# A change to a kernel

A Trainium2 kernel in raw Bass. Each change is traced through the code before it is run; then its result is given, and at the end why.

## The inputs

From the reference program:

~~~python
D_MODEL = 1024
BATCH = 1
SEQ = 512
DEPTH = 2
HEAD_DIM = 64
A_WIDTH = D_MODEL // 2
A_HEADS = A_WIDTH // HEAD_DIM
CHUNK = 128
B_WIDTH = D_MODEL // 2
CONV_WIDTH = 31
IN_WIDTH = 2 * A_WIDTH + 2 * B_WIDTH
ATTN_HEADS = D_MODEL // HEAD_DIM
DILATED_PATTERNS = ((128, 1), (512, 4), (2048, 16))
BLOCK = 128
ROPE_THETA = 10000.0
D_FF = 2816
FFN_CONV_WIDTH = 3
EPS = 1e-6
NEG = -1e30
NSA_Q_HEADS = 6
NSA_KV_HEADS = 2
NSA_HPG = NSA_Q_HEADS // NSA_KV_HEADS
NSA_WIDTH = NSA_Q_HEADS * HEAD_DIM
N_BRANCH = 3
NSA_KV_COLS = N_BRANCH * 2 * NSA_KV_HEADS * HEAD_DIM
CMP_BLOCK = 32
CMP_STRIDE = 16
CMP_HIDDEN = 64
SEL_BLOCK = 64
SEL_TOP_N = 16
WINDOW = 512
FORCE_SCORE = 1.0e4
GLA_HEADS = 6
GLA_DK = 32
GLA_DV = 64
GLA_WIDTH = GLA_HEADS * GLA_DV
GLA_GATE_RANK = 16
GLA_GATE_NORM = 16.0
GLA_CHUNK = 64
POOL_WINDOWS = (2, 4, 8, 16)
POOL_GROUPS = 4
POOL_GROUP = 64
POOL_WIDTH = POOL_GROUPS * POOL_GROUP
MIX_WIDTH = NSA_WIDTH + GLA_WIDTH + POOL_WIDTH
D_FF_2 = 4 * D_MODEL
def setup_inputs(seed=0):
    out = dict(first_inputs(seed))
    for name, value in second_inputs(seed + 1).items():
        if name != "x":
            out[name + "_2"] = value
    return out
def setup_inputs(seed=0):
    import zlib
    import numpy as np
    out = dict(_drawn_inputs(seed))
    spreads = {}
    factors = {'even_norm_g': 2.928,
     'even_b_in': 2.966,
     'even_v_ln_g': 8.0,
     'even_v_ln_b': 8.0,
     'even_b_s': 5.792,
     'even_conv_ln_g': 4.707,
     'even_conv_ln_b': 5.315,
     'odd_norm_g': 8.0,
     'ffn_norm_g': 2.909,
     'ffn_conv_b': 2.888,
     'cmp_pos_2': 22.687,
     'gla_b_gate_2': 8.0,
     'gla_norm_g_2': 23.32,
     'pool_scale_2': 22.406,
     'cmp_w1_2': 2.687}
    for name, (base, spread) in spreads.items():
        noise = np.random.default_rng([zlib.crc32(name.encode()), seed]).standard_normal(out[name].shape)
        drawn = base * np.exp(spread * noise) if base else spread * noise
        out[name] = jnp.asarray(drawn.astype(out[name].dtype))
    for name, factor in factors.items():
        out[name] = (out[name] * factor).astype(out[name].dtype)
    return out
~~~

## The kernel

This version passes the check below. Parts that the changes do not touch are left out, as marked.

~~~python
from contextlib import ExitStack
import numpy as np
import concourse.bass as bass
from concourse import mybir
F32 = mybir.dt.float32
F32R = mybir.dt.float32r
I32 = mybir.dt.int32
ALU = mybir.AluOpType
ACT = mybir.ActivationFunctionType
AX = mybir.AxisListType
P = 128
T = 512
TT = T // P
D = 1024
DC = D // P
X_PARTS = 4
HALF = D // 2
HC = HALF // P
TAPS = 31
# ... lines 20 to 32 left out
GLA_CHUNK = 64
GLA_CHUNKS = T // GLA_CHUNK
DEPTH2 = 2
# ... lines 36 to 38 left out
ALPHA = float((2 * DEPTH2) ** 0.25)
# ... lines 40 to 44 left out
RANK = 16
# ... lines 46 to 48 left out
GATE_ROW = 32
# ... lines 50 to 62 left out
OUTS = {"even": (E_OUT, 4, 4), "f0": (F_DOWN[0], 0, FC), "odd": (O_OUT, 0, PAIRS), "f1": (F_DOWN[1], 0, FC)}
for _l in range(DEPTH2):
# ... lines 65 to 80 left out
for _l in range(DEPTH2):
    VECS += [(f"gla_norm_g{_l}", 3), (f"pool_scale{_l}", 2), (f"ln1_g{_l}", DC), (f"ln1_b{_l}", DC),
             (f"ln2_g{_l}", DC), (f"ln2_b{_l}", DC)]
VEC_AT = {}
VEC_COLS = 0
for _n, _w in VECS:
# ... lines 87 to 93 stand in the diff
TAB_AT = {}
TAB_COLS = 0
for _n, _w in TABLES:
    TAB_AT[_n] = (TAB_COLS, _w)
    TAB_COLS += _w
TAB_EVEN = TAB_AT["swap2"][0]
# ... lines 100 to 105 left out
LAYER_NORMS = [f"ln{a}_{l}" for l in range(DEPTH2) for a in (1, 2)]
ADD = {n: 2 * HC + 1 + i for i, n in enumerate(LAYER_NORMS)}
ORDER = (2, 3, 4, 5, 6, 7, 0, 1)
CENT = {n: 2 * HC + DC * i for i, n in enumerate(LAYER_NORMS)}
PART = {n: 1 + i for i, n in enumerate(["f0", "odd", "f1", "final"] + LAYER_NORMS)}
NORM, _at = {}, 0
for _i, (_n, _w) in enumerate([("even", DC), ("v", HC), ("conv", HC), ("f0", DC), ("odd", DC), ("f1", DC), ("final", DC)]
# ... lines 113 to 118 stand in the diff
    _at += _w
H_FILL = {n: DC * i for i, n in enumerate(
    ["even", "even_out", "f0", "odd", "f1"] + [f"{a}{l}" for l in range(DEPTH2) for a in ("in", "out", "up")])}
XR = {n: DC * i for i, n in enumerate(
    ["f0", "odd", "f1", "final"] + [f"{a}{l}" for l in range(DEPTH2) for a in ("ln1_", "half", "ln2_")])}
def z_bank(s):
    return (s + (s >= Z_OG)) % 2
def make_tables():
    t = {}
# ... lines 128 to 133 stand in the diff
    for base in (0, HD):
        for d in range(half2):
            swap2[base + half2 + d, base + d] = -1.0
            swap2[base + d, base + half2 + d] = 1.0
    t["swap2"] = swap2
    pos = np.arange(T, dtype=np.float32)
    inv = (np.float32(10000.0) ** (-np.arange(half, dtype=np.float32) / np.float32(half))).astype(np.float32)
# ... lines 141 to 143 left out
    inv2 = (np.float32(500000.0) ** (-np.arange(half2, dtype=np.float32) * np.float32(2.0) / np.float32(16))).astype(np.float32)
    ang2 = (pos[None, :] * inv2[:, None]).astype(np.float32)
    cos2, sin2 = np.ones((HD, T)), np.zeros((HD, T))
# ... lines 147 to 149 left out
    same = (i[:, None] // GLA_CHUNK) == (i[None, :] // GLA_CHUNK)
    t["cumulate"] = same & (i[:, None] <= i[None, :])
    t["gla_mask"] = same & (i[:, None] <= i[None, :])
    t["head_mean"] = ((i[:, None] // HD) == (i[None, :] // HD)) / HD
    dist = P * (3 - np.arange(T)[None, :] // P) + i[:, None] - np.arange(T)[None, :] % P
# ... lines 155 to 158 left out
    token = P * np.arange(TT)[None, :, None] + i[:, None, None]
    last = CMP_STRIDE * np.arange(N_CMP)[None, None, :] + CMP_BLOCK - 1
    t["cmp_mask"] = np.where(last <= token, 0.0, BIG).reshape(P, TT * N_CMP)
    count, window = np.zeros((P, 2, POOL_PAD)), np.zeros((P, 2))
    for g, w in enumerate((2, 4, 8, 16)):
        rows = slice(HD * (g % 2), HD * (g % 2) + HD)
        count[rows, g // 2, :] = 1.0 / np.minimum(np.arange(POOL_PAD) + 1, w)
# ... lines 166 to 168 left out
    return np.concatenate([np.asarray(t[n], np.float32).reshape(P, w) for n, w in TABLES], axis=1)
def program(nc, wstream, xt, vecs, tables, spatial_w, spatial_b, gate_w, pool_w, cmp_w1, cmp_w2, cmp_p, out):
    with ExitStack() as ctx:
        def sb(name, shape, dt=F32, scope=ctx):
            return scope.enter_context(nc.sbuf_tensor(name, shape, dt))
        def sem(name):
            return ctx.enter_context(nc.semaphore(name))
        PS = ctx.enter_context(nc.psum_tensor("PS", [P, 8, T], F32))
        TAB = sb("TAB", [P, TAB_COLS])
        sb("FILL", [P, TAB_FILL])
        X = sb("X", [P, DC, T])
# ... lines 180 to 185 left out
        RSTD = sb("RSTD", [P, T])
        STD = sb("STD", [P, T])
        VEC = sb("VEC", [P, VEC_COLS])
        WARM = sb("WARM", [P, len(NORM)])
        def vec(name, j=0):
            return VEC[:, VEC_AT[name] + j:VEC_AT[name] + j + 1]
        def tab(name):
            at, w = TAB_AT[name]
            return TAB[:, at:at + w]
        with ExitStack() as even:
            NB = sb("NB", [P, DC, T], scope=even)
            CB = sb("CB", [P, HC, PAD + T], scope=even)
# ... lines 198 to 200 left out
            V = sb("V", [P, HC, T], scope=even)
# ... lines 202 to 207 left out
            RSTDV = sb("RSTDV", [P, T], scope=even)
        TAPD = Y[:].rearrange("p a b -> p (a b)")[:, 0:TAPS * P].rearrange("p (k m) -> p k m", m=P)
        with ExitStack() as ffn:
            sb("FILLF", [P, SCOPE_FILL], scope=ffn)
            NBF = sb("NBF", [P, DC, T], scope=ffn)
# ... lines 213 to 218 left out
        with ExitStack() as odd:
# ... lines 220 to 232 left out
            PB = sb("PB", [P, 2, 1280], scope=odd)
# ... lines 234 to 237 left out
        with ExitStack() as mixer:
# ... lines 239 to 264 left out
            PU = sb("PU", [P, 2, POOL_PAD + T], scope=mixer)
# ... lines 266 to 283 left out
        def keys_high(b, e, rows=slice(0, P)):
# ... lines 285 to 290 left out
        with ExitStack() as ffn2:
            sb("FILL2", [P, SCOPE_FILL], scope=ffn2)
            NB2 = sb("NB2", [P, DC, T], scope=ffn2)
# ... lines 294 to 306 left out
        y_done = sem("y_done")
        x_ready = sem("x_ready")
        h_hi = sem("h_hi")
        h_lo = sem("h_lo")
        n_sq = sem("n_sq")
        n_part = sem("n_part")
        n_sum = sem("n_sum")
# ... lines 314 to 319 stand in the diff
        e_z = sem("e_z")
        e_sig = sem("e_sig")
        e_glu = sem("e_glu")
        e_gelu = sem("e_gelu")
        e_conv = sem("e_conv")
        e_diag = sem("e_diag")
        e_conv3 = sem("e_conv3")
# ... lines 327 to 415 left out
        ROW_AT = {3: 0, 2: 512, 0: 896, 1: 1024}
# ... lines 417 to 424 left out
        def _(sp):
            def load_x(n):
                w = DC // X_PARTS
                sp.dma_start(X[:, n * w:(n + 1) * w, :], xt[:, n * w:(n + 1) * w, :]).then_inc(x_loaded[n], 16)
# ... lines 429 to 443 left out
            for n in range(DC):
                sp.wait_ge(x_new, DC * (2 * DEPTH2 - 1) + n + 1)
                sp.dma_start(out[:, n, :], X[:, n, :]).then_inc(out_stored, 16)
            sp.wait_ge(out_stored, 16 * DC)
        @block.gpsimd
        def _(pool):
# ... lines 450 to 453 left out
            def fold(dst, src, last, ready, at):
                for n in range(1, last + 1):
                    pool.wait_ge(ready, at + n + 1)
# ... lines 457 to 459 left out
                ins.then_inc(n_part, 1)
            def fold_squares(buf, nm, last=DC - 1):
                fold(buf[:, 0, :], buf, last, n_sq, NORM[nm][0])
            def fold_x(nm):
                fold(MU[:], X, DC - 2, x_ready, XR[nm])
            pool.wait_ge(r_loaded, 32)
            fold_squares(NBF, "f0")
            fold_squares(NBO, "odd")
            fold_squares(NBF, "f1")
            fold_squares(NBF, "final", DC - 2)
            for l in range(DEPTH2):
                pool.wait_ge(tile_done, L_IN[l])
                for dst, src in ((GW, gate_w), (PW, pool_w), (W2, cmp_w2), (CP, cmp_p), (W1, cmp_w1)):
                    pool.dma_start(dst[:], src[l]).then_inc(m_loaded, 16)
                pool.memset(PU[:, :, 0:POOL_PAD], 0.0)
                pool.memset(AT[:], 0.0).then_inc(m_zero, 1)
                for n in range(2):
# ... lines 477 to 479 left out
                    src, width = PU[:, n, :], 1
                    for dst in (PA, PD) if n == 0 else (PA, PD, PA, PD):
                        first = 2 * width - 1
                        pool.tensor_tensor(dst[:, first:], src[:, first:], src[:, first - width:POOL_PAD + T - width], ALU.add)
                        pool.drain()
                        src, width = dst, 2 * width
                    for half, win in ((0, PA), (1, PD)):
                        rows = slice(half * HD, (half + 1) * HD)
                        early = tab("inv_count")[rows, n * POOL_PAD:(n + 1) * POOL_PAD]
                        pool.tensor_tensor(win[rows, 0:POOL_PAD], win[rows, POOL_PAD:2 * POOL_PAD], early, ALU.mult)
                        pool.drain()
                        pool.tensor_scalar(win[rows, 2 * POOL_PAD:], win[rows, 2 * POOL_PAD:],
                                           tab("inv_window")[rows, n:n + 1], None, ALU.mult)
# ... lines 493 to 502 left out
        def _(act):
            def split_hi(i, c, first=False):
                b = c % 2
                act.wait_ge(w_loaded[b], 16 * (i + c // 2 + 1))
                if not first:
                    act.wait_ge(tile_done, 2 * i + c - 1)
                act.activation(WH[:, b, :], RAW[:, b, :], ACT.Copy).then_inc(w_hi, 1)
            def squares(buf, src, order, ready, base):
                for q, n in enumerate(order):
                    act.wait_ge(ready, base + q + 1)
                    act.activation(buf[:, n, :], src[:, n, :], ACT.Square).then_inc(n_sq, 1)
            def bring_root(nm):
                n = NORM[nm][1]
                act.activation(WARM[:, n:n + 1], tab("ones")[:, 0:1], ACT.Sqrt)
            def root(nm, bank, width):
# ... lines 518 to 524 stand in the diff
                    act.activation(HH[:, n, :], buf[:, n, :], ACT.Copy).then_inc(h_hi, 1)
            def fill_scaled(buf, gain, waits):
                for n in range(DC):
                    act.wait_ge(*waits[n])
                    high_scaled(n, gain)
                    square(buf, n)
            def high_scaled(n, gain):
                act.activation(HH[:, n, :], X[:, n, :], ACT.Identity, scale=vec(gain, n)).then_inc(h_hi, 1)
            def square(buf, n):
                act.activation(buf[:, n, :], X[:, n, :], ACT.Square).then_inc(n_sq, 1)
            def new_x(nm, n):
                act.wait_ge(x_ready, XR[nm] + n + 1)
            split_hi(0, 0, first=True)
            act.wait_ge(c_loaded, 32)
            bring_root("even")
            fill_scaled(NB, "even_norm_g", [(x_loaded[n * X_PARTS // DC], 16) for n in range(DC)])
            split_hi(0, 1, first=True)
            root("even", 2, D)
            for j in range(HC):
# ... lines 544 to 548 left out
                act.activation(SIG[:], ZE[:, 1, :], ACT.Sigmoid, bias=vec("even_b_in", 12 + j)).then_inc(e_sig, 1)
            def gelu(s):
                j = s - 2 * HC
                act.wait_ge(e_z, s + 1)
                dst = V[:, j, :] if j < HC else U[:, j - HC, :]
                act.activation(dst, ZE[:, s % 2, :], ACT.Gelu_apprx_tanh,
                               bias=vec("even_b_in", 4 + j if j < HC else j - HC)).then_inc(e_gelu, 1)
# ... lines 556 to 558 left out
            for j in range(HC):
# ... lines 560 to 562 left out
                for k in range(*DIAG_PARTS[j:j + 2]):
                    ins = act.activation(TAPD[:, k, :], tab("identity"), ACT.Identity,
                                         scale=vec("even_conv_w", (HC - 1) * TAPS + k))
                ins.then_inc(e_diag, 1)
            squares(NB, V, range(HC), n_cent, 0)
# ... lines 568 to 571 left out
            for n in range(HC):
                act.wait_ge(n_row, ROWS["v"] + n + 1)
                act.activation(V[:, n, :], NB[:, n, :], ACT.Identity, scale=vec("even_v_ln_g", n),
                               bias=vec("even_v_ln_b", n)).then_inc(e_vaff, 1)
# ... lines 576 to 584 left out
            act.activation(CONV[:, HC - 1, :], PS[:, 7, :], ACT.Identity, bias=vec("even_conv_b", HC - 1)).then_inc(e_kept3, 1)
# ... lines 586 to 593 left out
            for n in range(HC):
                if n % 2 == 0:
                    split_hi(0, E_OUT + 2 + n // 2)
                act.wait_ge(n_row, ROWS["conv"] + n + 1)
                act.activation(Y[:, HC + n, :], NB[:, n, :], ACT.Silu, scale=vec("even_conv_ln_g", n),
                               bias=vec("even_conv_ln_b", n))
# ... lines 600 to 614 left out
            def conv_ffn(l):
# ... lines 616 to 619 left out
                def last_tap(i, b, first=False):
# ... lines 621 to 624 left out
                    act.activation(ACCS[:, b, :], ZF[:, b, :], ACT.Identity, scale=w[:, 2:3], bias=w[:, 3:4]).then_inc(f_acc, 1)
# ... lines 626 to 655 left out
            def exps(u, PB=PB, NEGMAX=NEGMAX, SUM=SUM):
                for q, i in enumerate(ROW_ORDER):
                    for e in range(2):
                        w = (i + 1) * P
                        act.wait_ge(at_max, 8 * u + 2 * q + e + 1)
                        row = PB[:, e, ROW_AT[i]:ROW_AT[i] + w]
                        act.activation(row, row, ACT.Exp, scale=-1.0, bias=NEGMAX[:, 4 * e + i:4 * e + i + 1],
                                       accum_out=SUM[:, 4 * e + i:4 * e + i + 1]).then_inc(at_exp, 1)
            def keep_pt(u, PT=PT):
                for e in range(2):
                    for part, cols in enumerate((slice(0, T), slice(T, 1280))):
                        act.wait_ge(at_pt, 4 * u + 2 * e + part + 1)
                        act.activation(PT[:, e, cols], head_banks(e)[:, cols], ACT.Copy).then_inc(at_ptc, 1)
# ... lines 669 to 740 left out
            def layer_norm(nm, fill):
# ... lines 742 to 744 left out
                bias = nm.replace("_", "_b")
                for n in range(DC):
                    act.wait_ge(n_row, ROWS[nm] + n + 1)
                    if fill is not None:
                        act.activation(HH[:, n, :], NB2[:, n, :], ACT.Identity, bias=vec(bias, n)).then_inc(h_hi, 1)
                    act.activation(X[:, n, :], NB2[:, n, :], ACT.Identity, bias=vec(bias, n)).then_inc(x_new, 1)
            def mix_layer(l):
# ... lines 752 to 786 left out
                def gate_logs():
# ... lines 788 to 793 left out
                    act.activation(LS[:], LS[:], ACT.Ln, bias=1.0).then_inc(g_soft, 1)
# ... lines 795 to 808 left out
                def inverse():
                    act.wait_ge(g_q, l + 1)
                    act.activation(GA[:], BC[:], ACT.Exp, scale=-1.0).then_inc(g_inv, 1)
# ... lines 812 to 822 left out
                def cmp_exp(jj):
                    act.wait_ge(c_sm, 2 * (NSA_PAIRS * l + jj) + 2)
                    act.activation(PC[:], PC[:], ACT.Exp, scale=-1.0).then_inc(c_x, 1)
# ... lines 826 to 847 left out
                def gla_root(n):
                    act.wait_ge(g_ms, 3 * l + n + 1)
                    act.wait_ge(g_ki, l + 1)
                    act.activation(SD[n], PS[:, 4, :], ACT.Sqrt, bias=tab("eps")[:, 0:1]).then_inc(g_sd, 1)
# ... lines 852 to 978 left out
        def _(pe):
            def project(i, c, bank=None):
                b = c % 2
                bank = b if bank is None else bank
                pe.wait_ge(w_lo, 2 * i + c + 1)
                for k in range(DC):
                    w = slice(k * P, (k + 1) * P)
                    pe.matmul(PS[:, bank, :], WH[:, b, w], HH[:, k, :], start=(k == 0), stop=False)
                    pe.matmul(PS[:, bank, :], WH[:, b, w], HL[:, k, :], start=False, stop=False)
                    last = pe.matmul(PS[:, bank, :], WL[:, b, w], HH[:, k, :], start=False, stop=(k == DC - 1))
                    if k == DC - 1:
                        last.then_inc(tile_done, 1)
            def add_rows(i, c, rh, rl, first, frees=None, order=ORDER):
                b = c % 2
                pe.wait_ge(w_lo, 2 * i + c + 1)
                for n in order if first else range(DC):
                    if frees and n in frees:
                        pe.wait_ge(*frees[n])
                    w = slice(n * P, (n + 1) * P)
                    pe.matmul(PS[:, n, :], WH[:, b, w], rh, start=first, stop=False)
# ... lines 999 to 1001 left out
            def add_chunk(name, n, bank, high, low, ks=None):
                first, rows, count = OUTS[name]
                for k in range(count) if ks is None else ks:
                    slot, at = divmod(n * count + k, DC)
                    slot += first + rows
                    b, w = slot % 2, slice(at * P, (at + 1) * P)
                    pe.wait_ge(w_lo, slot + 1)
                    rh, rl = high[:, rows + k, :], low[:, rows + k, :]
                    pe.matmul(PS[:, bank, :], WH[:, b, w], rh, start=(rows + k == 0), stop=False)
                    pe.matmul(PS[:, bank, :], WH[:, b, w], rl, start=False, stop=False)
                    last = pe.matmul(PS[:, bank, :], WL[:, b, w], rh, start=False, stop=(k == count - 1))
# ... lines 1013 to 1026 left out
            def sum_rows(buf, bank, waits, done):
                for q, (n, *wait) in enumerate(waits):
                    pe.wait_ge(*wait)
                    pe.matmul(PS[:, bank, :], tab("ones"), buf[:, n, :], start=(q == 0), stop=(q == len(waits) - 1))\
                      .then_inc(done, 1)
            def sum_squares(buf, n, bank, nm, final):
                pe.wait_ge(n_sq, NORM[nm][0] + n + 1)
                last = pe.matmul(PS[:, bank, :], tab("ones"), buf[:, n, :], start=(n == 0), stop=final)
                if final:
                    last.then_inc(n_sum, 1)
            def sum_folded(buf, nm):
                pe.wait_ge(n_part, PART[nm])
                pe.matmul(PS[:, 2, :], tab("ones"), buf[:, 0, :], start=True, stop=True).then_inc(n_sum, 1)
            def sum_last(bank, folded, buf, ready, at, nm, done):
                pe.wait_ge(n_part, PART[nm])
# ... lines 1042 to 1047 stand in the diff
                for step in range(DC + behind):
                    for b in range(tiles):
                        k = step - b * behind
                        if not 0 <= k < DC:
                            continue
                        if b and k == 0:
                            pe.wait_ge(w_lo, 2 * i + 2)
                        w = slice(k * P, (k + 1) * P)
# ... lines 1056 to 1062 left out
                    if buf and step >= behind:
                        sum_squares(buf, step - behind, 2, nm, step == DC + 1)
            pe.wait_ge(c_loaded, 32)
            first_tiles(0, H_FILL["even"], 1, NB, "even")
# ... lines 1067 to 1075 left out
                        pe.wait_ge(e_diag, DIAG_PARTS.index(k) + 1)
                    last = pe.matmul(PS[:, 7, :], TAPD[:, k, :], CB[:, HC - 1, k:k + T], start=(k == 0), stop=(k == TAPS - 1))
                    if k == TAPS - 1:
                        last.then_inc(e_conv3, 1)
            for s in range(1, 12):
                tile(s)
            taps(0)
# ... lines 1083 to 1089 stand in the diff
            for t in range(TT):
                for n in range(HC):
                    pe.wait_ge(e_vaff, n + 1)
                    last = pe.transpose(PS[:, 2 + t, n * P:(n + 1) * P], V[:, n, t * P:(t + 1) * P], tab("identity"))
                last.then_inc(e_vt, 1)
            taps(2)
            tile(15)
# ... lines 1097 to 1106 left out
            for n in range(HC):
                sum_squares(NB, n, 7, "conv", n == HC - 1)
            frees = {n: (e_y, n - 1) for n in (3, 4, 5)} | {7: (n_std, NORM["conv"][1] + 1), 0: (e_z, 16)}
# ... lines 1110 to 1119 left out
            def conv_ffn(l):
                base = F_UP[l] // 2
                first_tiles(base, H_FILL[f"f{l}"], 1)
                sum_folded(NBF, f"f{l}")
# ... lines 1124 to 1128 left out
                add_chunks(f"f{l}", MH, ML, (f_mlo, FC * l), ("odd", "final")[l])
            conv_ffn(0)
            def scores(short, full, frees):
                for i in ROW_ORDER:
                    w = (i + 1) * P
                    for e in range(2):
                        bank = 2 + 3 * e + ROW_AT[i] // T
                        if i and bank in frees:
                            pe.wait_ge(*frees[bank])
                        short(head_banks(e)[:, ROW_AT[i]:ROW_AT[i] + w], e, slice(i * P, w), slice(0, w), i > 0)
                for i in ROW_ORDER:
                    w = (i + 1) * P
                    for e in range(2):
                        last = full(head_banks(e)[:, ROW_AT[i]:ROW_AT[i] + w], e, slice(i * P, w), slice(0, w), i != 2)
# ... lines 1143 to 1163 left out
            def turn_v(j):
                pe.wait_ge(o_v, j + 1)
                for t in range(TT):
                    last = pe.transpose(PS[:, 4 + 3 * (t // 2), T // 2 + (t % 2) * P:T // 2 + (t % 2 + 1) * P],
                                        VRAW[:, t * P:(t + 1) * P], tab("identity"))
                last.then_inc(o_turn, 1)
            def pair_scores(j):
                def short(out, e, qs, ks, start):
                    own = slice(e * HD, (e + 1) * HD)
# ... lines 1173 to 1210 left out
            for t in range(TT):
                last = pe.transpose(PS[:, 1, t * P:(t + 1) * P], VRAW[:, t * P:(t + 1) * P], tab("identity"))
            last.then_inc(o_turn, 1)
            turn_p(PAIRS - 1)
            pe.wait_ge(o_vt, PAIRS)
            values(PAIRS - 1, VT)
            add_chunk("odd", 1, 1, OH, OL, heads[:5])
            pe.wait_ge(o_lo, PAIRS)
            add_chunk("odd", 0, 0, OH, OL, (PAIRS - 1,))
            add_chunk("odd", 1, 1, OH, OL, range(5, PAIRS))
# ... lines 1221 to 1231 stand in the diff
                    if s == Z_OG:
                        kept(s - 1)
                    elif s == Z_OG + 1:
                        pe.wait_ge(v_kept, 2 * l + 2)
                    elif s >= 2:
                        kept(s - 2)
# ... lines 1238 to 1242 left out
                def gate_logits():
                    kept(Z_GATE)
                    for t in range(TT):
                        last = pe.transpose(PS[:, 6, t * P:(t + 1) * P], ZT[:, Z_GATE, t * P:(t + 1) * P], tab("identity"))
# ... lines 1247 to 1252 left out
                def cumulate():
                    pe.wait_ge(g_ls, l + 1)
                    for a in range(2):
                        for t in range(TT):
                            last = pe.matmul(PS[0:GK, 4 + a, t * P:(t + 1) * P], LS[:, t, a * GK:(a + 1) * GK], tab("cumulate"),
                                             start=True, stop=True)
                    last.then_inc(g_cum, 1)
                def swap(q):
# ... lines 1261 to 1263 left out
                    pe.matmul(PS[:, SWAPS[q][1], :], tab("swap2"), ZT[:, SWAPS[q][0], :], start=True, stop=True)\
                      .then_inc(r_swap, 1)
                def hidden(kv):
                    pe.wait_ge(c_tb, 2 * l + kv + 1)
                    for t in range(CMP_BLOCK):
                        for g in range(2):
                            rows = slice(g * HD, (g + 1) * HD)
# ... lines 1271 to 1273 left out
                def turn_values(b):
                    kept((Z_VS, Z_VW)[b])
                    for t in range(TT):
                        last = pe.transpose(PS[:, (3, 1)[b], t * P:(t + 1) * P], ZT[:, (Z_VS, Z_VW)[b], t * P:(t + 1) * P],
                                            tab("identity"))
# ... lines 1279 to 1354 left out
                def within(n):
# ... lines 1356 to 1359 left out
                    for t in range(TT):
                        cols = slice(t * P, (t + 1) * P)
# ... lines 1362 to 1367 left out
                def gla_values(n):
# ... lines 1369 to 1377 left out
                    for c in range(1, GLA_CHUNKS):
                        cols = slice(c * GLA_CHUNK, (c + 1) * GLA_CHUNK)
# ... lines 1380 to 1385 left out
                def gla_squares(n):
# ... lines 1387 to 1389 left out
                    pe.matmul(PS[:, 4, :], tab("head_mean"), ZT[:, SQ[n], :], start=True, stop=True).then_inc(g_ms, 1)
# ... lines 1391 to 1493 left out
            for l in range(DEPTH2):
# ... lines 1495 to 1499 left out
        def _(dve):
# ... lines 1501 to 1504 left out
            def mean(bank, width, ready, count):
                dve.wait_ge(ready, count)
                dve.tensor_scalar(MU[:], PS[:, bank, :], 1.0 / width, None, ALU.mult)
                dve.drain()
            def centre(buf, order):
                for n in order:
                    dve.tensor_tensor(buf[:, n, :], buf[:, n, :], MU[:], ALU.subtract).then_inc(n_cent, 1)
            def spread(nm, rstd=RSTD):
# ... lines 1513 to 1522 stand in the diff
            def low(buf, n, fill):
                dve.wait_ge(h_hi, fill + n + 1)
                dve.tensor_tensor(HL[:, n, :], buf[:, n, :], HH[:, n, :].bitcast(F32), ALU.subtract).then_inc(h_lo, 1)
            def low_scaled(n, gain, fill):
                dve.wait_ge(h_hi, fill + n + 1)
                dve.scalar_tensor_tensor(HL[:, n, :], X[:, n, :], vec(gain, n), HH[:, n, :].bitcast(F32), ALU.mult,
                                         ALU.subtract).then_inc(h_lo, 1)
            def add_chunk(name, n, scale=None):
                whole, count = CHUNK[name, n]
                dve.wait_ge(tile_done if whole else y_done, count)
                if scale is None:
                    ins = dve.tensor_tensor(X[:, n, :], X[:, n, :], PS[:, BANKS[name][n], :], ALU.add)
                else:
                    ins = dve.scalar_tensor_tensor(X[:, n, :], X[:, n, :], scale, PS[:, BANKS[name][n], :], ALU.mult, ALU.add)
# ... lines 1537 to 1542 left out
            spread("even")
            def normed(s):
# ... lines 1545 to 1549 left out
                dve.tensor_tensor(ZE[:, s % 2, :], PS[:, s % 2, :], RSTD[:], ALU.mult).then_inc(e_z, 1)
            def glu(j):
# ... lines 1552 to 1554 left out
                dve.scalar_tensor_tensor(CB[:, j, PAD:], ZE[:, 0, :], vec("even_b_in", 8 + j), SIG[:], ALU.add, ALU.mult)\
                   .then_inc(e_glu, 1)
            def tap(n, k, before):
                src = CB[:, n, k:k + T]
                w = vec("even_conv_w", n * TAPS + k)
                if k == 0:
                    ins = dve.tensor_scalar(CONV[:, n, :], src, w, vec("even_conv_b", n), ALU.mult, ALU.add)
                else:
                    dve.wait_ge(e_conv, before)
                    ins = dve.scalar_tensor_tensor(CONV[:, n, :], src, w, CONV[:, n, :], ALU.mult, ALU.add)
                ins.then_inc(e_conv, 1)
            def two_chunks(first, last):
                for k in range(first, last):
                    for n in range(2):
                        tap(n, k, 2 * k + n - 1)
            def third_chunk(first, last):
                for k in range(first, last):
# ... lines 1572 to 1575 left out
            def mix_y(n):
                dve.wait_ge(e_mix, n + 1)
                dve.tensor_tensor(MIX[:, n % 2, :].rearrange("p (a b) -> p a b", a=TT),
                                  PS[:, 2 + n, :].rearrange("p (a b) -> p a b", a=TT),
                                  BS[:, n:n + 1, :].to_broadcast([P, TT, P]), ALU.add)
                dve.drain()
                dve.wait_ge(e_gelu, HC + n + 1)
                dve.tensor_tensor(Y[:, n, :], MIX[:, n % 2, :], U[:, n, :], ALU.mult).then_inc(e_y, 1)
# ... lines 1584 to 1587 left out
                    glu(s // 2)
                taps = (0, 0, 0, 0, 3, 2, 2, 2, 2, 3, 2, 3)[s]
                two_chunks(done, done + taps)
                done += taps
            two_chunks(done, done + 6)
            mean(2, HALF, n_add, HC)
            centre(V, range(HC))
# ... lines 1595 to 1603 stand in the diff
            third_chunk(0, 22)
            step(15)
            third_chunk(22, TAPS)
            dve.wait_ge(s_loaded, 32)
            mean(6, HALF, n_add, 2 * HC)
            centre(CONV, range(HC))
            mix_y(0)
# ... lines 1611 to 1617 left out
            spread("conv", RSTDV)
            for n in range(HC):
                dve.tensor_tensor(NB[:, n, :], CONV[:, n, :], RSTDV[:], ALU.mult).then_inc(n_row, 1)
# ... lines 1621 to 1634 left out
            def conv_ffn(l):
# ... lines 1636 to 1638 left out
                spread(f"f{l}")
                def normed(i, b, first=False):
                    if not first:
                        dve.wait_ge(f_conv, 2 * FC * l + 2 * i + b - 1)
                    dve.wait_ge(tile_done, 2 * (base + i) + b + 1)
                    dve.tensor_tensor(ZF[:, b, :], PS[:, b, :], RSTD[:], ALU.mult).then_inc(f_z, 1)
                def taps(i, b):
                    w = VEC[:, bass.ds(VEC_AT[cv] + 8 * i + 4 * b, 4)]
                    dve.wait_ge(f_acc, 2 * FC * l + 2 * i + b + 1)
                    for back in (1, 2):
                        acc = ACCS[:, b, back:T]
                        ins = dve.scalar_tensor_tensor(acc, ZF[:, b, 0:T - back], w[:, 2 - back:3 - back], acc, ALU.mult, ALU.add)
# ... lines 1651 to 1653 left out
                def gated(i, first=False):
                    if not first:
# ... lines 1656 to 1658 left out
                    dve.tensor_tensor(MID[:], SG[:], ACCS[:, 1, :], ALU.mult).then_inc(f_mid, 1)
# ... lines 1660 to 1689 left out
            def maxima(u, mask, PB=PB, NEGMAX=NEGMAX, SUM=SUM):
                for q, i in enumerate(ROW_ORDER):
                    for e in range(2):
                        w = (i + 1) * P
                        row = slice(ROW_AT[i], ROW_AT[i] + w)
# ... lines 1695 to 1699 left out
            def divide(u, gates=None, PB=PB, SUM=SUM, RCP=RCP):
                for e in range(2):
# ... lines 1702 to 1707 left out
                    for i in range(TT):
                        row = PB[:, e, ROW_AT[i]:ROW_AT[i] + (i + 1) * P]
# ... lines 1710 to 1712 left out
            def rope(dst, side, j, c):
                dve.wait_ge(o_raw, 2 * j + side + 1)
                dve.tensor_tensor(dst, PS[:, c % 2, :], COSR, ALU.mult).then_inc(o_cos, 1)
# ... lines 1716 to 1718 left out
            def low_q(j):
                dve.wait_ge(o_high, 2 * j + 2)
                for e in range(2):
                    own, other = slice(e * HD, (e + 1) * HD), slice((1 - e) * HD, (2 - e) * HD)
                    ins = dve.scalar_tensor_tensor(QS[other, e, :], QR[own, :], -SCORE_SCALE, QS[own, e, :].bitcast(F32),
                                                   ALU.mult, ALU.subtract)
                ins.then_inc(o_low, 1)
            def low_k(j):
                dve.wait_ge(o_high, 2 * j + 1)
                for e in range(2):
                    own = slice(e * HD, (e + 1) * HD)
                    ins = dve.tensor_tensor(KL[own, :], KR[own, :], KS[own, e, :].bitcast(F32), ALU.subtract)
                ins.then_inc(o_low, 1)
            def normed_v(m, c, b):
                dve.wait_ge(tile_done, O_QKV + 6 * m + c + 1)
                dve.tensor_tensor(VRAW[:], PS[:, b, :], RSTD[:], ALU.mult).then_inc(o_v, 1)
# ... lines 1735 to 1740 left out
            spread("odd")
            dve.tensor_tensor(COSR, tab("cos"), RSTD[:], ALU.mult)
            dve.tensor_tensor(SINR, tab("sin"), RSTD[:], ALU.mult)
# ... lines 1744 to 1774 left out
            divide(PAIRS - 1)
            heads_low(PAIRS - 1)
            for n in range(DC):
                if n:
                    split_lo(0, O_OUT + n + 1)
                add_chunk("odd", n)
# ... lines 1781 to 1787 stand in the diff
                for n in range(DC):
# ... lines 1789 to 1799 stand in the diff
                        dve.scalar_tensor_tensor(HL[:, n - 1, :], NB2[:, n - 1, :], vec(bias, n - 1), HH[:, n - 1, :].bitcast(F32),
                                                 ALU.add, ALU.subtract).then_inc(h_lo, 1)
            def mix_layer(l):
                z0 = L_IN[l]
                def lo(s):
                    split_lo(0, z0 + s)
                def kept(s):
# ... lines 1807 to 1813 left out
                def from_end():
                    dve.wait_ge(g_grow, l + 1)
                    for a in range(2):
                        bc = chunked(BC[:])[:, a]
                        ends = bc[:, :, GLA_CHUNK - 1:GLA_CHUNK].to_broadcast([GK, GLA_CHUNKS, GLA_CHUNK])
                        ins = dve.tensor_tensor(chunked(GB[:])[:, a], ends, bc, ALU.subtract)
                    ins.then_inc(g_diff, 1)
                def decay_queries():
                    kept(Z_GQ + 1)
                    q = ZT[0:GK, Z_GQ:Z_GQ + 2, :]
                    dve.scalar_tensor_tensor(q, q, GLA_DK ** -0.5, GA[:], ALU.mult, ALU.mult).then_inc(g_q, 1)
                def decay_keys():
                    kept(Z_GK + 1)
                    dve.wait_ge(g_end, l + 1)
                    dve.tensor_tensor(GB[:], ZT[0:GK, Z_GK:Z_GK + 2, :], GB[:], ALU.mult).then_inc(g_ke, 1)
                def inverse_keys():
                    dve.wait_ge(g_inv, l + 1)
                    k = ZT[0:GK, Z_GK:Z_GK + 2, :]
                    dve.tensor_tensor(k, k, GA[:], ALU.mult).then_inc(g_ki, 1)
                def turn(q):
                    dve.wait_ge(r_swap, 6 * l + q + 1)
                    z = ZT[:, SWAPS[q][0], :]
                    dve.tensor_tensor(z, z, tab("cos2"), ALU.mult)
                    dve.tensor_tensor(MU[:], PS[:, SWAPS[q][1], :], tab("sin2"), ALU.mult)
# ... lines 1838 to 1840 left out
                def low_queries(jj):
                    dve.wait_ge(k_high, 5 * l + 2 + jj)
                    for e in range(2):
                        own, other = slice(e * HD, (e + 1) * HD), slice((1 - e) * HD, (2 - e) * HD)
# ... lines 1845 to 1847 left out
                def low_keys(b):
                    dve.wait_ge(k_own, 2 * l + b + 1)
                    for e in range(2):
                        own = slice(e * HD, (e + 1) * HD)
# ... lines 1852 to 1883 left out
                def cmp_divide(jj):
# ... lines 1885 to 1897 left out
                    dve.tensor_tensor(PC[:], PC[:], share, ALU.mult).then_inc(c_p, 1)
# ... lines 1899 to 1950 left out
                def gla_gate(n):
                    dve.wait_ge(g_sil, l + 1)
                    o = ZT[:, Z_GV + n, :]
                    dve.tensor_tensor(o, o, ZT[:, Z_OG + n, :], ALU.mult).then_inc(g_y, 1)
# ... lines 1955 to 2037 left out
            def square_ffn(l):
                for half in range(2):
                    up = L_IN[l] + Z_TILES + DC + half * 2 * F2H
                    done = F2C * l + F2H * half
                    with dve.Fori(0, F2H // 2) as i:
                        for b in range(2):
                            dve.wait_ge(q_relu, done + 2 * i + b + 1)
                            dve.tensor_tensor(SB[:, b, :], RB[:, b, :], RB[:, b, :], ALU.mult).then_inc(q_sq, 1)
# ... lines 2046 to 2074 left out
def lay_out(a):
# ... lines 2076 to 2081 left out
        both = np.stack([up[:, :FF].reshape(D, FC, P), up[:, FF:].reshape(D, FC, P)], 2).reshape(D, 2 * FF)
# ... lines 2083 to 2087 left out
    for l in range(DEPTH2):
        w = a["w_in_2"][l]
        at = np.cumsum([0, 384, 768, 18, 192, 192, 384, 16, 384, 256])
        q, kv, gates, gq, gk, gv, rank, og, pu = (w[:, at[n]:at[n + 1]] for n in range(9))
        none = np.zeros((D, P), np.float32)
        first = np.concatenate([rank, none[:, :GATE_ROW - RANK], gates, none[:, :P - GATE_ROW - gates.shape[1]]], 1)
# ... lines 2094 to 2097 left out
        cols = np.concatenate([first, kv[:, 0], kv[:, 1], pu, *threes, gv, kv[:, 2], kv[:, 3], *head, kv[:, 4], kv[:, 5], og], 1)
# ... lines 2099 to 2152 left out
~~~

## The check

Each version is built for the chip and then run in the instruction-level simulator with its race detector on. The run must end, and the outputs must be finite and agree with the reference within bounds. A version can fail by a data race, a semaphore race, a deadlock, NaN or inf, wrong values, a read of memory that it has not written, or a refusal by the build. The simulator fills memory that was never written with NaN and refuses most reads of bytes that still belong to an earlier tile.

## Change 1, to the kernel above

~~~diff
--- before.py
+++ after.py
@@ -87,7 +87,7 @@
     VEC_AT[_n] = VEC_COLS
     VEC_COLS += _w
 VEC_EVEN = VEC_AT["odd_norm_g"]
-TABLES = [("identity", P), ("ones", P), ("eps", 2), ("swap2", P), ("cumulate", P), ("head_mean", P),
+TABLES = [("identity", P), ("ones", P), ("eps", 2), ("pick", TT), ("swap2", P), ("cumulate", P), ("head_mean", P),
           ("dilated", T), ("causal", T), ("cos", T), ("sin", T), ("cos2", T), ("sin2", T),
           ("cmp_mask", TT * N_CMP), ("inv_count", 2 * POOL_PAD),
           ("inv_window", 2), ("bias_row", 1), ("gla_mask", P)]
@@ -113,6 +113,8 @@
                               + [(f"ln{a}_{l}", DC) for l in range(DEPTH2) for a in (1, 2)]):
     NORM[_n] = (_at, _i)
     _at += _w
+WIDE = {n: i + 1 for i, n in enumerate(["v", "final"] + [f"ln{a}_{l}" for l in range(DEPTH2) for a in (1, 2)])}
+QUARTER = 32
 ROWS, _at = {}, 0
 for _n, _w in [("v", HC), ("conv", HC), ("final", DC)] + [(f"ln{a}_{l}", DC) for l in range(DEPTH2) for a in (1, 2)]:
     ROWS[_n] = _at
@@ -128,6 +130,7 @@
     i = np.arange(P)
     t["identity"] = np.eye(P)
     t["ones"] = np.ones((P, P))
+    t["pick"] = i[:, None] == QUARTER * np.arange(TT)[None, :]
     t["eps"] = np.tile([EPS, LN_EPS], (P, 1))
     swap2 = np.zeros((P, P))
     half, half2 = HD // 2, 8
@@ -314,6 +317,8 @@
         n_add = sem("n_add")
         n_cent = sem("n_cent")
         n_std = sem("n_std")
+        n_inv = sem("n_inv")
+        n_wide = sem("n_wide")
         n_row = sem("n_row")
         e_pad = sem("e_pad")
         e_mask = sem("e_mask")
@@ -518,7 +523,8 @@
                 n = NORM[nm][1]
                 eps = tab("eps")[:, 1:2] if nm.startswith("ln") else tab("eps")[:, 0:1]
                 act.wait_ge(n_sum, n + 1)
-                act.activation(STD[:], PS[:, bank, :], ACT.Sqrt, scale=1.0 / width, bias=eps).then_inc(n_std, 1)
+                cols = slice(0, P if nm in WIDE else T)
+                act.activation(STD[:, cols], PS[:, bank, cols], ACT.Sqrt, scale=1.0 / width, bias=eps).then_inc(n_std, 1)
             def rows_hi(buf, base):
                 for n in range(DC):
                     act.wait_ge(n_row, base + n + 1)
@@ -1042,6 +1048,19 @@
                 pe.matmul(PS[:, bank, :], tab("ones"), folded, start=True, stop=False)
                 pe.wait_ge(ready, at + DC)
                 pe.matmul(PS[:, bank, :], tab("ones"), buf[:, DC - 1, :], start=False, stop=True).then_inc(done, 1)
+            def sum_quarters(src, bank, ready, first, final):
+                pe.wait_ge(*ready)
+                for q in range(TT):
+                    last = pe.matmul(PS[q * QUARTER:(q + 1) * QUARTER, bank, 0:P], tab("ones")[:, 0:QUARTER],
+                                     src[:, q * P:(q + 1) * P], start=first, stop=final)
+                if final:
+                    last.then_inc(n_sum, 1)
+            def widen(nm, bank):
+                pe.wait_ge(n_inv, WIDE[nm])
+                for q in range(TT):
+                    pick = tab("pick")[:, q:q + 1].to_broadcast([P, P])
+                    last = pe.matmul(PS[:, bank, q * P:(q + 1) * P], pick, STD[:, P:2 * P], start=True, stop=True)
+                last.then_inc(n_wide, 1)
             def first_tiles(i, fill, tiles, buf=None, nm=None):
                 pe.wait_ge(w_lo, 2 * i + 1)
                 behind = DC // 2 if tiles == 2 else 2 if buf else 0
@@ -1083,7 +1102,8 @@
             sum_rows(V, 2, [(n, e_gelu, n + 1) for n in range(HC)], n_add)
             tile(12)
             for n in range(HC):
-                sum_squares(NB, n, 3, "v", n == HC - 1)
+                sum_quarters(NB[:, n, :], 3, (n_sq, NORM["v"][0] + n + 1), n == 0, n == HC - 1)
+            widen("v", 4)
             tile(13)
             taps(1)
             tile(14)
@@ -1221,11 +1241,14 @@
             for n, bank in zip(range(2, DC), (4, 5, 6, 7, 3, 2)):
                 add_chunk("odd", n, bank, OH, OL)
             conv_ffn(1)
-            sum_last(2, NBF[:, 0, :], NBF, n_sq, NORM["final"][0], "final", n_sum)
+            sum_quarters(NBF[:, 0, :], 2, (n_part, PART["final"]), True, False)
+            sum_quarters(NBF[:, DC - 1, :], 2, (n_sq, NORM["final"][0] + DC), False, True)
+            widen("final", 3)
             def layer_norm(nm):
                 sum_last(0, MU[:], X, x_ready, XR[nm], nm, n_add)
                 for n in range(DC):
-                    sum_squares(NB2, n, 3, nm, n == DC - 1)
+                    sum_quarters(NB2[:, n, :], 3, (n_sq, NORM[nm][0] + n + 1), n == 0, n == DC - 1)
+                widen(nm, 2)
             def mix_layer(l):
                 z0 = L_IN[l]
                 def tile(s):
@@ -1513,10 +1536,14 @@
                 dve.wait_ge(n_std, NORM[nm][1] + 1)
                 dve.reciprocal(rstd[:], STD[:])
                 dve.drain()
+            def spread_wide(nm):
+                dve.wait_ge(n_std, NORM[nm][1] + 1)
+                dve.reciprocal(STD[:, P:2 * P], STD[:, 0:P]).then_inc(n_inv, 1)
+                dve.wait_ge(n_wide, WIDE[nm])
             def rows(buf, src, gain, fill):
                 for n in range(DC + 1):
                     if n < DC:
-                        dve.scalar_tensor_tensor(buf[:, n, :], src[:, n, :], vec(gain, n), RSTD[:], ALU.mult, ALU.mult)\
+                        dve.scalar_tensor_tensor(buf[:, n, :], src[:, n, :], vec(gain, n), PS[:, 3, :], ALU.mult, ALU.mult)\
                            .then_inc(n_row, 1)
                     if n:
                         low(buf, n - 1, fill)
@@ -1595,9 +1622,9 @@
             two_chunks(done + 6, done + 7)
             step(12)
             two_chunks(done + 7, done + 9)
-            spread("v", RSTDV)
+            spread_wide("v")
             for n in range(HC):
-                dve.tensor_tensor(NB[:, n, :], V[:, n, :], RSTDV[:], ALU.mult).then_inc(n_row, 1)
+                dve.tensor_tensor(NB[:, n, :], V[:, n, :], PS[:, 4, :], ALU.mult).then_inc(n_row, 1)
             step(13)
             two_chunks(done + 9, TAPS)
             step(14)
@@ -1781,7 +1808,7 @@
                 low_scaled(n, "ffn_norm_g1", H_FILL["f1"])
             conv_ffn(1)
             split_lo(0, L_IN[0] + 1)
-            spread("final")
+            spread_wide("final")
             rows(X, X, "final_norm_g", H_FILL["in0"])
             def layer_norm(nm, fill, slot=None):
                 dve.wait_ge(n_add, ADD[nm])
@@ -1789,11 +1816,11 @@
                     dve.scalar_tensor_tensor(X[:, n, :], PS[:, 0, :], -1.0 / D, X[:, n, :], ALU.mult, ALU.add).then_inc(n_cent, 1)
                 if slot:
                     split_lo(0, slot)
-                spread(nm)
+                spread_wide(nm)
                 gain, bias = nm.replace("_", "_g"), nm.replace("_", "_b")
                 for n in range(DC + 1):
                     if n < DC:
-                        dve.scalar_tensor_tensor(NB2[:, n, :], X[:, n, :], vec(gain, n), RSTD[:], ALU.mult, ALU.mult)\
+                        dve.scalar_tensor_tensor(NB2[:, n, :], X[:, n, :], vec(gain, n), PS[:, 2, :], ALU.mult, ALU.mult)\
                            .then_inc(n_row, 1)
                     if n and fill is not None:
                         dve.wait_ge(h_hi, fill + n)
~~~

### Trace

1. Hunks in order.
- TABLES and make_tables: new table "pick", TT = 4 columns, placed before "swap2"; `pick[p, q] = (p == 32q)`.
- WIDE: v=1, final=2, ln1_0=3, ln2_0=4, ln1_1=5, ln2_1=6. QUARTER = 32.
- New semaphores n_inv, n_wide.
- ACT root: for names in WIDE, reads PS[:, bank, 0:128] and writes STD[:, 0:128].
- PE sum_quarters: four matmuls into PS[32q:32q+32, bank, 0:128]. PE widen: four matmuls into PS[:, bank, 128q:128q+128], stationary operand a broadcast of pick, moving operand STD[:, 128:256].
- PE calls: v sums in bank 3, widens to 4; final sums in 2, widens to 3; layer norms sum in 3, widen to 2.
- DVE spread_wide: reciprocal STD[:, 0:128] to STD[:, 128:256], increments n_inv, waits n_wide.
- DVE readers: rows reads bank 3, v reads bank 4, layer_norm reads bank 2, in place of RSTD/RSTDV.

2. Table. "eps" ends at 258, pick takes 258:262, TAB_EVEN becomes 262, so pick lies in the early part with identity and ones, before `pe.wait_ge(c_loaded, 32)`. The load lines are left out. TAB grows by 16 bytes per partition; FILL uses TAB_FILL, whose definition is left out, so no total can be formed.

3. Values. For q: lhsT = ones[128, 32], rhs = src[:, 128q:128q+128]; output partitions 32q..32q+31, column j holds the sum over partitions for token 128q+j, accumulated over n. root gives STD[p, j] for token 128(p//32)+j on all 128 partitions. widen: out[m, 128q+j] = sum_p pick[p, q]·STD[p, 128+j] = STD[32q, 128+j], the reciprocal for token 128q+j. All 128 partitions of STD[:, 128:256] are written by the reciprocal and finite, so the zero weights add zero. The mapping is right.

4. Written-bits. Four groups open in one bank: does a later start=True clear an earlier group? The Trainium skill, "PSUM — Partial Sum Buffer", gives the zero region as bank × written quadrants, with groups in different quadrants independent. q = 0..3 are quadrants 0..3, so n=0 starts each and n=1..last add. In widen each matmul has start and stop, clears bits but not data, and nothing accumulates afterwards. Closed.

5. Operand legality. Outputs start at 0, 32, 64, 96, which the Trainium skill, "TensorE: Matmul & The Clock Gate", lists as column tile positions; all four use row tile 0, so the row-tile collision does not arise. That page also notes a quadrant-3 bug in the xbus table, without tying it to output placement. The stationary pick has step 0 in its free dimension: dim 0 still steps one row; on a zero step for fp32 weights the Trainium skill does not say. The DVE readers each have one PSUM tensor input, beside an SBUF input and SBUF scalar. Open risk, no printed refusal.

6. Semaphore counts. n_sum: still one increment per norm, on the last matmul; matmuls complete in program order, so it covers all four quadrants. "final": n_part wait PART["final"] and n_sq wait NORM+DC match the removed sum_last waits. n_inv and n_wide count in order v, final, ln1_0, ln2_0, ln1_1, ln2_1, matching WIDE 1..6, each with one incrementing engine. The chain n_sum, n_std, n_inv, n_wide has no cycle by itself.

7. Cycle through PE stalling at widen("v"). PE waits n_inv ≥ 1 before tile(13). DVE before spread_wide runs step(12), needing tile 12 (already issued), and taps on CB chunks 0, 1. ACT must reach root("v") after `squares(NB, V, range(HC), n_cent, 0)`; lines 568 to 571 are left out. Before the change root("v") needed n_sum, which PE issued before tile(13); anything ACT does before root can wait on tile_done of tile 12 at most through split_hi, `tile_done ≥ 2i+c-1`, for c ≤ 14 (count 13). gelu(13) would need e_z 14, which DVE gives in step(13), after spread("v") waited n_std; so in the passing code gelu(13) already follows root("v"). split_hi(15) waits tile_done 14, tile 13; its place is not printed. No printed cycle.

8. Bank 4 for v, before. Earlier printed writers: banks 0, 1 (tiles), 2 (even squares, sum_rows), 3 (sum_quarters), 7 (taps). No earlier use of bank 4 is printed.

9. Bank 4 for v, after. Next writer: `pe.transpose(PS[:, 2 + t, ...])`, t=2 is bank 4, after `pe.wait_ge(e_vaff, n + 1)`. At t=0 the loop waits e_vaff 1..4; e_vaff 4 follows ACT's wait n_row ≥ ROWS["v"]+4, the increment on DVE's fourth multiply. Multiplies n=0..2 each are covered by ACT's waits 1..3. All bank 4 reads end before t=2. Bank 3 (t=1): root's read precedes via n_std, n_inv. Closed. The line writing bank 6 for conv is left out.

10. STD[:, 128:256]. DVE writes it, PE reads it. Earlier accesses: ACT's full STD write for "even" and DVE's spread read, followed by drain; ACT's write is ordered by n_std. Next full write root("conv") waits n_sum, incremented by later matmuls than widen. Later wide roots write 0:128 after n_sum, after widen, after n_inv, which covers the reciprocal's read. The next reciprocal write follows DVE's n_wide wait. The removed drain is replaced by n_inv and n_wide.

11. Bank 3 for final, before. conv_ffn(1)'s add_chunks accumulates output chunks in BANKS["f1"], definition left out, read by DVE add_chunk. widen waits n_inv 2, from the reciprocal after n_std, after n_sum, after squares of every chunk, which wait x_ready from each add_chunk (n_part for 0..6, n_sq for 7). Every bank read is thereby complete.

12. Bank 3 for final, after. rows reads bank 3 for n=0..7. PE then runs first tiles of layer 0 in banks 0, 1, each k needing h_hi/h_lo of chunk k; finishing tile 0 needs chunk 7, from n_row through rows_hi and low. Later bank 3 writes (turn_values among them) follow tile 0 in matmul order. Closed, given the wait lines 1056 to 1062, left out.

13. Bank 2 for layer norms. Before: readers are DVE add_chunk, covered through x_ready, sum_last, n_cent, squares, n_sum, n_inv. After: ln1 is followed by first tiles with fill H_FILL["up"], needing all eight chunks, whose h_hi follows n_row ROWS+n+1; ln2_0 likewise with in1; ln2_1 has no later matmul. With tiles == 2 the banks are b = 0, 1. DVE alone touches bank 2 during its reads. Closed.

14. RSTD staleness. RSTD is no longer refreshed by final or layer norms; the printed readers (normed, normed_v, COSR, SINR) follow their own spread. No reader in mix_layer is printed.

15. Weighing. No race, count error or value error follows from printed lines. The riskiest new access is DVE's read of bank 4 against the t=2 transposes, closed by `pe.wait_ge(e_vaff, n + 1)` at t=0. Remaining doubt is the step-0 stationary operand and the output at partition 96. The forecast is a pass.

Verdict before the run: it passes the check (chance of passing: 60 in 100).

### Result

The version passed the check.

## Why change 1 passed

A near version failed with a data race:

~~~text
PsumBankConflict: PSUM bank conflict (core 0): PE WRITE(PS) and the earlier PE WRITE(PS) both use PSUM bank 4, partitions 0-31, and nothing orders them: the earlier instruction is PE instruction #351 and engine PE is only synchronized with PE instructions through #350. PSUM collision: two Tensor Engine matmuls from different row tiles (stationary operands at SBUF partitions 0 and 32, tiling mode 32x128) write the same PSUM bank quadrant (partitions 0-127 and 0-127) without ordering. The PE array runs different row tiles of one tiling mode concurrently; on trn2 this is NRT error 1004 (PSUM_COLLISION) at 4 or more fp32 columns per matmul and silently wrong sums at 1-2 columns.
[cut]
~~~

From that version to this one:

~~~diff
--- before.py
+++ after.py
@@ -88,5 +88,5 @@
     VEC_COLS += _w
 VEC_EVEN = VEC_AT["odd_norm_g"]
-TABLES = [("identity", P), ("ones", P), ("eps", 2), ("swap2", P), ("cumulate", P), ("head_mean", P),
+TABLES = [("identity", P), ("ones", P), ("eps", 2), ("pick", TT), ("swap2", P), ("cumulate", P), ("head_mean", P),
           ("dilated", T), ("causal", T), ("cos", T), ("sin", T), ("cos2", T), ("sin2", T),
           ("cmp_mask", TT * N_CMP), ("inv_count", 2 * POOL_PAD),
@@ -131,4 +131,5 @@
     t["identity"] = np.eye(P)
     t["ones"] = np.ones((P, P))
+    t["pick"] = i[:, None] == QUARTER * np.arange(TT)[None, :]
     t["eps"] = np.tile([EPS, LN_EPS], (P, 1))
     swap2 = np.zeros((P, P))
@@ -1058,6 +1059,6 @@
                 pe.wait_ge(n_inv, WIDE[nm])
                 for q in range(TT):
-                    row = slice(q * QUARTER, q * QUARTER + 1)
-                    last = pe.matmul(PS[:, bank, q * P:(q + 1) * P], tab("ones")[row, :], STD[row, P:2 * P], start=True, stop=True)
+                    pick = tab("pick")[:, q:q + 1].to_broadcast([P, P])
+                    last = pe.matmul(PS[:, bank, q * P:(q + 1) * P], pick, STD[:, P:2 * P], start=True, stop=True)
                 last.then_inc(n_wide, 1)
             def first_tiles(i, fill, tiles, buf=None, nm=None):
~~~

The weakest place is `widen`. Four back-to-back matmuls write all 128 partitions of one bank, at columns 128q to 128q+127, with no wait between them. The rule is stated both in the message and in the Trainium skill, "PSUM — Partial Sum Buffer": unordered TensorE writes from different row tiles of one tiling mode into one bank × quadrant collide. The message gives error 1004 at 4 or more fp32 columns, and these matmuls write 128.

The near version selected the row by slicing, `tab("ones")[row, :]` and `STD[row, P:2 * P]`, with `row` starting at 0, 32, 64 and 96. Each q therefore fell in its own row tile. The message names bank 4, stationary operands at partitions 0 and 32, and mode 32x128. That fits q = 0 and q = 1 of `widen("v", 4)`, likely with #351 as q = 0. Disjoint columns did not separate them.

This version uses `pick = tab("pick")[:, q:q + 1].to_broadcast([P, P])` against `STD[:, P:2 * P]`. Both operands start at partition 0 and span 128 partitions, so all four matmuls share one row tile. The 0/1 table selects row 32q, and the reciprocal has written every partition that the zeros multiply. `sum_quarters` also reads from partition 0 and writes separate quadrants. Behaviour on a chip is not run.

The trace in hindsight. One detail of step 5 is false: not every DVE reader has an SBUF scalar, since the `v` reader `dve.tensor_tensor(NB[:, n, :], V[:, n, :], PS[:, 4, :], ALU.mult)` has none; its one PSUM input, the point that matters, holds. Step 5 came closest to the deciding point: "all four use row tile 0" closes the row-tile collision, but for the `sum_quarters` outputs. For `widen` it looked only at the step-0 operand. Step 15 named the bank 4 read against the transposes as the riskiest access, while the near version broke inside `widen`. Steps 2, 7, 11, 12 and 13 rested on left-out lines, among them the table load, BANKS and the waits in `first_tiles`. The pass settles that the build and the simulator accept the step-0 stationary operand and the output at partition 96. On a chip both are not run.

To carry over. When several matmuls write the same PSUM bank and quadrant with no wait between them, check the start partition and height of each stationary operand. Operands in different row tiles of one tiling mode collide even on disjoint columns, while full-height operands from partition 0 stay in one row tile.
